# A change to a kernel

A Trainium2 kernel in raw Bass. Each change is traced through the code before it is run; then its result is given, and at the end why.

## The inputs

From the reference program:

~~~python
D_MODEL = 1024
BATCH = 1
SEQ = 512
DEPTH = 1
DEC_BATCH = 8
DEC_SEQ = 4
PAST_LEN = 256
PAGE_SIZE = 128
HEAD_DIM = 64
N_HEADS_FOX = 8
N_HEADS_DIL = 8
W_FOX = N_HEADS_FOX * HEAD_DIM
W_DIL = N_HEADS_DIL * HEAD_DIM
D_MIX = W_FOX + W_DIL
N_IN = 3 * W_FOX + 3 * W_DIL + N_HEADS_FOX
DIL_CONFIGS = ((128, 1), (512, 4), (2048, 16))
MAX_WINDOW = 2048
Q_BLOCK = 128
N_BUCKETS = 32
MAX_DISTANCE = 2048
N_KEYS = 128
N_EXPERTS = N_KEYS * N_KEYS
PEER_HEADS = 8
PEER_TOPK = 16
D_QUERY = 256
PEER_BLOCK = 256
RMS_EPS = 1e-6
FORGET_BIAS_INIT = 3.0
kernel_name = "hymba_fox_dilated_peer_step"
_drawn_inputs = setup_inputs
def setup_inputs(seed: int = 0) -> dict:
    key = jax.random.key(seed)
    ks = jax.random.split(key, 24)
    f32 = jnp.float32
    n_pages = PAST_LEN // PAGE_SIZE
    n_used = DEC_BATCH * n_pages
    n_pool = n_used + max(1, n_used // 4)
    win_buf = min(MAX_WINDOW, PAST_LEN)
    def nrm(k, shape, scale):
        return jax.random.normal(k, shape, f32) * scale
    return {
        "x_prompt": nrm(ks[0], (BATCH, SEQ, D_MODEL), 1.0),
        "x_sample": nrm(ks[1], (DEC_BATCH, DEC_SEQ, D_MODEL), 1.0),
        "cache_k_fox": nrm(ks[2], (DEPTH, n_pool, PAGE_SIZE, N_HEADS_FOX, HEAD_DIM), 1.0),
        "cache_v_fox": nrm(ks[3], (DEPTH, n_pool, PAGE_SIZE, N_HEADS_FOX, HEAD_DIM), 1.0),
        "cache_logf_fox": jax.nn.log_sigmoid(FORGET_BIAS_INIT + nrm(ks[4], (DEPTH, n_pool, PAGE_SIZE, N_HEADS_FOX), 1.0)),
        "cache_k_win": nrm(ks[5], (DEPTH, DEC_BATCH, win_buf, N_HEADS_DIL, HEAD_DIM), 1.0),
        "cache_v_win": nrm(ks[6], (DEPTH, DEC_BATCH, win_buf, N_HEADS_DIL, HEAD_DIM), 1.0),
        "page_table": jax.random.permutation(ks[7], n_pool)[:n_used].reshape(DEC_BATCH, n_pages).astype(jnp.int32),
        "g_attn": 1.0 + nrm(ks[8], (DEPTH, D_MODEL), 0.02),
        "w_in": nrm(ks[9], (DEPTH, D_MODEL, N_IN), D_MODEL ** -0.5),
        "b_fgate": FORGET_BIAS_INIT + nrm(ks[10], (DEPTH, N_HEADS_FOX), 0.1),
        "g_out_fox": 1.0 + nrm(ks[11], (DEPTH, W_FOX), 0.02),
        "g_out_dil": 1.0 + nrm(ks[12], (DEPTH, W_DIL), 0.02),
        "w_out": nrm(ks[13], (DEPTH, D_MIX, D_MODEL), D_MIX ** -0.5),
        "rel_bias": nrm(ks[14], (N_BUCKETS, N_HEADS_DIL), 0.5),
        "g_ffn": 1.0 + nrm(ks[15], (DEPTH, D_MODEL), 0.02),
        "w_query": nrm(ks[16], (DEPTH, D_MODEL, PEER_HEADS * D_QUERY), D_MODEL ** -0.5),
        "sub_keys": nrm(ks[17], (DEPTH, 2, N_KEYS, D_QUERY // 2), (D_QUERY // 2) ** -0.5),
        "u_experts": nrm(ks[18], (DEPTH, N_EXPERTS, D_MODEL), D_MODEL ** -0.5),
        "v_experts": nrm(ks[19], (DEPTH, N_EXPERTS, D_MODEL), (PEER_HEADS * PEER_TOPK) ** -0.5),
        "g_final": 1.0 + nrm(ks[20], (D_MODEL,), 0.02),
    }
def setup_inputs(seed=0):
    import zlib
    import numpy as np
    out = dict(_drawn_inputs(seed))
    spreads = {}
    factors = {'g_out_fox': 16.925, 'g_out_dil': 17.678, 'g_ffn': 30.288, 'g_final': 8.715}
    for name, (base, spread) in spreads.items():
        noise = np.random.default_rng([zlib.crc32(name.encode()), seed]).standard_normal(out[name].shape)
        drawn = base * np.exp(spread * noise) if base else spread * noise
        out[name] = jnp.asarray(drawn.astype(out[name].dtype))
    for name, factor in factors.items():
        out[name] = (out[name] * factor).astype(out[name].dtype)
    return out
~~~

## The kernel

This version passes the check below. Parts that the changes do not touch are left out, as marked.

~~~python
import math
import numpy as np
import concourse.bass as bass
from concourse import mybir
from contextlib import ExitStack
F32 = mybir.dt.float32
F32R = mybir.dt.float32r
U32 = mybir.dt.uint32
BF16 = mybir.dt.bfloat16
ACT = mybir.ActivationFunctionType
ALU = mybir.AluOpType
AX = mybir.AxisListType
P = 128
D = 1024
KD = D // P
SEQ, DEC_B, DEC_S, PAST = 512, 8, 4, 256
PAGE = 128
NS = DEC_B * DEC_S
NT = SEQ + NS
TT = SEQ // P + 1
NTP = TT * P
# ... lines 22 to 31 left out
TD = SEQ - P
# ... lines 33 to 39 left out
SR = NSLOT // SG
ROW = SG + 1
def rows(t):
    return P if t < TT - 1 else NS
def build(nc, A, O):
    ctx = ExitStack()
    persistent = ExitStack()
    def sem(name):
        return ctx.enter_context(nc.semaphore(name))
    def sb(stack, name, shape, dt=F32, side="left"):
        return stack.enter_context(nc.sbuf_tensor(name, shape, dt, side=side))
    def ps(stack, name, shape):
        return stack.enter_context(nc.psum_tensor(name, shape, F32))
# ... lines 53 to 58 left out
    with ctx:
# ... lines 60 to 65 left out
        mid_hi = sb(persistent, "mid_hi", [P, KD, NT], F32R)
        mid_lo = sb(persistent, "mid_lo", [P, KD, NT], F32R)
        mstat = sb(persistent, "mstat", [P, TT, 2])
        rows_done = sem("rows_done")
        tiles_done = sem("tiles_done")
        passed = sem("passed")
        brief_sems, late_sems = [], []
        def brief(name):
            brief_sems.append(nc.alloc_semaphore(name=name))
            return brief_sems[-1]
        def late_sem(name):
            late_sems.append(nc.alloc_semaphore(name=name))
            return late_sems[-1]
# ... lines 79 to 103 stand in the diff
            def clear(dve):
                nc.vector.memset(stat[:], 1.0).then_inc(cleared, 1)
            def mean(dve, g):
                a, b = GROUPS[g]
                dve.wait_ge(squared, b)
                nc.vector.tensor_scalar(stat[:, a:b], stat[:, a:b], 1.0 / D, EPS, ALU.mult, ALU.add).then_inc(meaned, 1)
            def invert(dve, g):
# ... lines 111 to 125 stand in the diff
                                        hi[:, k0:k0 + 4, t * P:t * P + r].bitcast(F32), ALU.subtract).then_inc(split_lo, 1)
            def first_group(dve):
                mean(dve, 0)
                invert(dve, 0)
            def scaled_rows(dve):
                row(dve, 0)
                row(dve, 1)
                mean(dve, 1)
                half_split_lo(dve, 0)
                half_split_lo(dve, 1)
                invert(dve, 1)
                for t in range(2, TT):
                    row(dve, t)
                    half_split_lo(dve, 2 * t - 2)
# ... lines 140 to 150 stand in the diff
                        for k in range(4):
                            d = (n % 2 * 4 + k) * P
# ... lines 153 to 159 stand in the diff
                count[0] += 1
                ins.then_inc(chain, 1)
                dve.wait_ge(chain, count[0])
            link(nc.vector.reciprocal(root, root))
            link(nc.vector.tensor_tensor(tmp, root, root, ALU.mult))
            link(nc.vector.tensor_tensor(tmp, tmp, x, ALU.mult))
            link(nc.vector.tensor_scalar(tmp, tmp, -0.5, 1.5, ALU.mult, ALU.add))
            return nc.vector.tensor_tensor(x, root, tmp, ALU.mult)
        def mm3(out, a_hi, a_lo, b_hi, b_lo, first, last):
            nc.tensor.matmul(out, a_hi, b_hi, start=first, stop=False)
            nc.tensor.matmul(out, a_hi, b_lo, start=False, stop=False)
            return nc.tensor.matmul(out, a_lo, b_hi, start=False, stop=last)
        def token_rows_product(st, tag, xhi, xlo, w, wld, w_dram, widths, evacuate, acc):
            w_tiles = len(widths)
            whi = sb(st, tag + "_whi", [P, 2, KD, max(widths)], F32R)
            wlo = sb(st, tag + "_wlo", [P, 2, KD, max(widths)], F32R)
            hi_done, lo_done, mm_done, out_done = (brief(f"{tag}_{n}") for n in ("hi_done", "lo_done", "mm_done", "out_done"))
            def on_sync(sp):
                for chunk in range(2, w_tiles):
                    sp.wait_ge(lo_done, chunk - 1)
                    sp.dma_start(w[:, chunk % 2, :, :widths[chunk]], w_dram[chunk]).then_inc(wld[chunk % 2], 16)
            def on_scalar(act, chunks=range(w_tiles)):
                for chunk in chunks:
                    act.wait_ge(wld[chunk % 2], 16 * (chunk // 2 + 1))
                    if chunk >= 2:
                        act.wait_ge(mm_done, (chunk - 1) * TT)
                    u, n = chunk % 2, widths[chunk]
                    nc.scalar.activation(whi[:, u, :, :n], w[:, u, :, :n], ACT.Copy).then_inc(hi_done, 1)
            def split_lo(dve, chunk):
                dve.wait_ge(hi_done, chunk + 1)
                u, n = chunk % 2, widths[chunk]
                nc.vector.tensor_tensor(wlo[:, u, :, :n], w[:, u, :, :n], whi[:, u, :, :n].bitcast(F32),
                                        ALU.subtract).then_inc(lo_done, 1)
            def first_on_vector(dve):
                dve.sem_inc(out_done, TT)
# ... lines 195 to 220 left out
        xhi = sb(proj, "xhi", [P, KD, NTP], F32R)
        xlo = sb(proj, "xlo", [P, KD, NTP], F32R)
# ... lines 223 to 226 left out
        with ExitStack() as st:
            x_in = sb(st, "x_in", [P, TT, D])
            gain = sb(st, "a_gain", [P, D])
            sq = sb(st, "a_sq", [P, D])
            xr = sb(st, "a_rows", [P, 2, D])
            stat, root, rtmp = (sb(st, "a_" + n, [P, TT]) for n in ("stat", "root", "rtmp"))
# ... lines 233 to 236 left out
            tp = [ps(st, f"a_tp{i}", [P, 4, P]) for i in range(3)]
            x_ld = [brief(f"x_ld{t}") for t in range(TT)]
            t_ld, t_clr, t_mm, t_ev, gain_ld, ident_ld = (brief("t_" + n) for n in ("ld", "clr", "mm", "ev", "gain", "ident"))
            n_sems = [brief("a_" + n) for n in NORM_SEMS]
            block = st.enter_context(nc.Block())
            @block.sync
            def _(sp):
# ... lines 244 to 247 left out
                sp.dma_start(gain[:], A["g_attn_row"].broadcast_to([P, D])).then_inc(gain_ld, 16)
# ... lines 249 to 257 left out
            @block.gpsimd
            def _(pool):
                nc.gpsimd.memset(xhi[:, :, NT:].bitcast(F32), 0.0)
                nc.gpsimd.memset(xlo[:, :, NT:].bitcast(F32), 0.0)
            def source(t):
# ... lines 263 to 269 stand in the diff
                    act.wait_ge(x_ld[t], 16)
                norm["statistics"](act, arrived)
                norm["split_hi"](act)
            @block.vector
            def _(dve):
                nc.vector.memset(relw[:], 0.0).then_inc(t_clr, 1)
                norm["clear"](dve)
                def gain_here():
                    dve.wait_ge(gain_ld, 16)
                def rows_of_bias():
                    dve.wait_ge(t_mm, 2)
                    nc.vector.tensor_scalar(brow[:, :SEQ], bp[:, :SEQ], SCALE8, None, ALU.mult).then_inc(t_ev, 1)
                    nc.vector.tensor_scalar(brow[:, SEQ:], bp[:, SEQ:], SCALE8, None, ALU.mult).then_inc(t_ev, 1)
                norm["first_group"](dve)
# ... lines 284 to 287 left out
            def _(pe):
                pe.wait_ge(ident_ld, 16)
                norm["turn"](pe, range(1))
                pe.wait_ge(t_ld, 48)
                nc.tensor.matmul(bp[:, :SEQ], relw[:], onehot[:, :SEQ], start=True, stop=True).then_inc(t_mm, 1)
                nc.tensor.matmul(bp[:, SEQ:], relw[:], onehot[:, SEQ:], start=True, stop=True).then_inc(t_mm, 1)
                norm["turn"](pe, range(1, TT))
# ... lines 295 to 304 left out
        with ExitStack() as st:
            w = w_qk
            whi = sb(st, "pwhi", [P, 2, KD, P], F32R)
            wlo = sb(st, "pwlo", [P, 2, KD, P], F32R)
# ... lines 309 to 313 left out
            hi_done, lo_done, mm_done, ev_done, kt_done, kn_done, k_out = (
# ... lines 315 to 327 left out
            def project_on_scalar(act):
                act.sem_inc(ev_done, 2)
                def split(m, u):
                    act.wait_ge(wld[u], 16 * m + 16)
                    act.wait_ge(mm_done, 2 * m + u + 1)
                    nc.scalar.activation(whi[:, u], w[:, u], ACT.Copy).then_inc(hi_done, 1)
                def turn(m, last):
# ... lines 335 to 364 left out
            def project_on_vector(dve):
# ... lines 366 to 368 left out
                def split(m, u):
                    dve.wait_ge(hi_done, 2 * m + u + 1)
                    nc.vector.tensor_tensor(wlo[:, u], w[:, u], whi[:, u].bitcast(F32), ALU.subtract).then_inc(lo_done, 1)
                def turn(m, last):
                    if last:
                        v_split_first(dve)
                    else:
                        split(m + 1, 0)
                    dve.wait_ge(ev_done, 2 * m + 4)
                    nc.vector.tensor_copy(qkT[:, 2 * m + 1, :], kz[:]).then_inc(kcopied, 1)
                    if not last:
                        split(m + 1, 1)
                        keep_k(dve, m)
# ... lines 382 to 739 left out
            def _(sp):
                project_on_sync(sp)
                values_on_sync(sp)
                attend_on_sync(sp)
            @block.gpsimd
            def _(pool):
                project_on_gpsimd(pool)
                attend_on_gpsimd(pool)
            @block.scalar
            def _(act):
                project_on_scalar(act)
                values_on_scalar(act)
                attend_on_scalar(act)
            @block.tensor
            def _(pe):
                project_on_tensor(pe)
                values_on_tensor(pe)
                attend_on_tensor(pe)
            @block.vector
            def _(dve):
                project_on_vector(dve)
                values_on_vector(dve)
                attend_on_vector(dve)
# ... lines 763 to 766 left out
        with ExitStack() as st:
# ... lines 768 to 791 left out
            def _(pool):
                nc.gpsimd.memset(qd[1][:], 0.0).then_inc(s["clear"], 1)
                pool.wait_ge(s["clear"], 3)
                spread_queries(1)
            @block.sync
            def _(sp):
                for u in range(2):
                    sp.dma_start(w_out[:, u], A["w_out"][u]).then_inc(w_out_loaded[u], 16)
                sp.dma_start(hmask[:], A["head_mask"]).then_inc(s["consts"], 16)
                sp.dma_start(sel[:], A["row_select"]).then_inc(s["consts"], 16)
                for b in range(DEC_B):
                    sp.wait_ge(s["s_mm"], b // GB + 1)
                    sp.dma_start(kc[:, b], A["k_win"][b]).then_inc(kwin[b // GB], 16)
                for b in range(DEC_B):
                    sp.wait_ge(s["pv"], b // GB + 1)
                    sp.dma_start(vc[:, b], A["v_win"][b].rearrange("(i p) n -> p i n", p=P)).then_inc(vwin[b // GB], 16)
# ... lines 808 to 815 left out
                nc.vector.tensor_copy(mstat[:, 0:TT - 1], stats.rearrange("p (t k) -> p t k", k=2)).then_inc(s["stat"], 1)
# ... lines 817 to 856 left out
                nc.vector.tensor_tensor(full_s[:], turned_o, gO[:].unsqueeze(2).broadcast_to([P, KD, NS]), ALU.mult).then_inc(s["turn"], 1)
# ... lines 858 to 860 left out
            def _(act):
                for i in range(4):
# ... lines 863 to 865 left out
                    nc.scalar.activation(E[:, i % 2], L[:, i % 2], ACT.Exp, bias=negm[:, i:i + 1], scale=-1.0,
                                         accum_out=den[:, i:i + 1]).then_inc(s["e"], 1)
# ... lines 868 to 871 left out
                for kind in range(2):
                    act.wait_ge(s["oev"], kind + 1)
                    nc.scalar.activation(sq_s[:], o_s[:, kind * 512:(kind + 1) * 512], ACT.Square,
                                         accum_out=mstat[:NS, TT - 1, kind:kind + 1]).then_inc(s["stat"], 1)
# ... lines 876 to 879 left out
            def _(pe):
# ... lines 881 to 937 left out
                last.then_inc(s["turn"], 1)
# ... lines 939 to 951 left out
        x2r = sb(tables, "x2r", [P, 2, D])
        query = ExitStack()
        x2hi, x2lo = mid_hi, mid_lo
        UR = 4
        uw = sb(query, "uw", [P, UR, KD, P])
        uhi = sb(query, "uhi", [P, 2, KD, P], F32R)
        ulo = sb(query, "ulo", [P, 2, KD, P], F32R)
        ge = sb(query, "gelu_out", [P, 2, TD])
        iota = sb(query, "iota", [P, P])
        pick = ExitStack()
# ... lines 962 to 964 left out
        slotT = sb(pick, "slotT", [P, 3, TD])
        early = ExitStack()
        w_q = sb(early, "qw", [P, 2, KD, P])
        keys = sb(early, "keys", [P, 2, NK])
        w_q_loaded = [sem(f"q_wld{u}") for u in range(2)]
        keys_loaded = sem("q_c")
        q_hi = sb(early, "qwhi", [P, 2, KD, P], F32R)
# ... lines 972 to 977 stand in the diff
            gain = sb(st, "f_gain", [P, D])
            whi = sb(st, "po_whi", [P, 2, KD, CW], F32R)
            wlo = sb(st, "po_wlo", [P, 2, KD, CW], F32R)
            partial = sb(st, "po_partial", [P, 2, CW])
            mroot, mtmp = (sb(st, "m_" + n, [P, TT, 2]) for n in ("root", "tmp"))
# ... lines 983 to 989 stand in the diff
            f_sems = [late_sem("f_" + n) for n in NORM_SEMS]
            block = st.enter_context(nc.Block())
            def source(t):
# ... lines 993 to 999 stand in the diff
                sp.dma_start(h[:NS, TT - 1, :], A["x_sample"]).then_inc(h_loaded, 16)
                sp.dma_start(gain[:], A["g_ffn_row"].broadcast_to([P, D])).then_inc(gain_ld, 16)
                for chunk in range(2, CHUNKS):
                    sp.wait_ge(lo_done, chunk - 1)
                    sp.dma_start(w_out[:, chunk % 2], A["w_out"][chunk]).then_inc(w_out_loaded[chunk % 2], 16)
                for u in range(2):
                    sp.dma_start(w_q[:, u], A["w_query"][u]).then_inc(w_q_loaded[u], 16)
                sp.dma_start(keys[:], A["sub_keys"]).then_inc(keys_loaded, 16)
                for r in range(UR):
                    sp.dma_start(uw[:, r], A["u_experts"][r]).then_inc(u_load[r], 16)
            @block.scalar
            def _(act):
                def split(chunk):
                    act.wait_ge(w_out_loaded[chunk % 2], 16 * (chunk // 2 + 1))
                    if chunk >= 2:
                        act.wait_ge(mm_done, (chunk - 1) * TT)
                    nc.scalar.activation(whi[:, chunk % 2], w_out[:, chunk % 2], ACT.Copy).then_inc(hi_done, 1)
                split(0)
                split(1)
                act.wait_ge(m_mean, 1)
                nc.scalar.activation(mroot[:], mstat[:], ACT.Sqrt).then_inc(m_root, 1)
                split(2)
                split(3)
# ... lines 1023 to 1047 stand in the diff
                split(0)
                split(1)
                dve.wait_ge(m_root, 1)
# ... lines 1051 to 1124 stand in the diff
        def hidden_gelu(act, m, i, store=True):
            act.wait_ge(h_mm, m + 3)
            act.wait_ge(ge_stored[i], (m - i) * 8 + 16)
            nc.scalar.activation(ge[:, i], hp[i][:, :TD], ACT.Gelu).then_inc(gelu_done, 1)
            if not store:
                return
            act.wait_ge(gelu_done, m + 3)
            act.dma_start(gelu_dram[:, bass.ds(m, 1)].rearrange("p i t -> p (i t)"), ge[:, i]).then_inc(ge_stored[i], 16)
        RT = 4
        QX, GX = 16, 8
        MIX = QX - 3
        NI = NCH // 2
        GTI = (NK - RT * NH - QX - GX) // NI
        G0 = RT * NH + QX
        assert G0 + GTI * NI + GX == NK and GTI % 2 == 0 and QX % 2 == 0 and GX % 2 == 0 and RT % 2 == 0
        table_prep = sem("table_prep")
        table_spread = sem("table_spread")
# ... lines 1142 to 1145 left out
        gathered = [sem(f"gathered{b}") for b in range(LOOK)]
# ... lines 1147 to 1151 left out
        TAIL = FIRST_DOTS + IN_TURNS
        assert PAIR_ROWS == LOOK and 0 < LAST_DOTS <= 3 * (GX - 3)
        names = ("tr", "trev", "cut", "oh", "dist", "first", "mm", "ev", "x2p", "tab", "dot", "act")
        gs = {n: sem("g_" + n) for n in names}
        u_table, v_table = A["u_rows"], A["v_experts"].rearrange("n p d -> (n p) d")
        def request(pool, n):
            row, b = divmod(n, ROW)
# ... lines 1159 to 1171 left out
        def last_fetch(pool, t):
            row, b = divmod(TAIL + t, ROW)
# ... lines 1174 to 1182 left out
        with ExitStack() as st:
            w = w_q
            whi, wlo = q_hi, q_lo
# ... lines 1186 to 1205 left out
            with ExitStack() as scores:
                zp = ps(scores, "qzp", [P, 2, SEQ])
                sp_ = ps(scores, "qsp", [P, 8, NK])
            gate = ExitStack()
            gp = [ps(gate, f"ggp{i}", [P, 4, P]) for i in range(2)]
            x2p = ps(gate, "x2p", [P, 2, D])
            tp = gp[0][:].rearrange("p a n -> p (a n)")[:, :TD]
            wld = w_q_loaded
            names = ("hi", "lo", "mm", "ev", "smm", "sev", "read", "topk", "exin", "ex", "sum", "chain", "clr")
            qs = {n: sem("q_" + n) for n in names}
            qs["c"] = keys_loaded
            def route_on_sync(sp):
                sp.dma_start(iota[:], A["iota"]).then_inc(qs["c"], 16)
                assert RT % UR == 0 and QX % UR == 0
# ... lines 1220 to 1232 stand in the diff
                    cols = slice(g * SR, (g + 1) * SR)
                    sp.dma_start(spread_idx[NS * g:NS * (g + 1), :, 0], sample_idx[:, cols]).then_inc(table_spread, 16)
                for e in range(MIX + UR, MIX + UR + 2):
                    u_fetch(sp, RT * NH + e, e % UR)
                sp.wait_ge(table_prep, 3)
                for g in range(SG):
                    cols = slice(g * SR, (g + 1) * SR)
                    sp.dma_start(spread_gate[NS * g:NS * (g + 1), :, 0], GG[:NS, TT - 1, cols]).then_inc(table_spread, 16)
                for e in range(MIX + UR + 2, QX + UR):
# ... lines 1242 to 1264 stand in the diff
                            request(pool, n)
# ... lines 1266 to 1272 stand in the diff
                def split(n, u, j):
                    act.wait_ge(wld[u], 16 * j + 16)
                    act.wait_ge(qs["mm"], n + 1)
                    nc.scalar.activation(whi[:, u], w[:, u], ACT.Copy).then_inc(qs["hi"], 1)
                def turn(j, last):
                    for u in range(2):
                        n = 2 * j + u
                        act.wait_ge(qs["mm"], n + 3)
# ... lines 1281 to 1288 stand in the diff
                        nc.scalar.activation(sc[:NS, u, TT - 1], sp_[:NS, TT - 1], ACT.Copy).then_inc(qs["sev"], 1)
# ... lines 1290 to 1311 stand in the diff
                    if e >= MIX:
                        act.wait_ge(gs["tr"], e - MIX + 1)
                        nc.scalar.activation(slotT[:, e - MIX], tp, ACT.Copy).then_inc(gs["trev"], 1)
# ... lines 1315 to 1321 stand in the diff
                        pe.wait_ge(qs["lo"], n + 3)
                        pe.wait_ge(qs["ev"], n + 1)
                        for k in range(KD):
                            for f in range(2):
                                last = mm3(zp[:, f, :HALF], whi[:, u, k], wlo[:, u, k],
# ... lines 1327 to 1333 stand in the diff
                        for t in range(TT):
                            r = rows(t)
                            last = nc.tensor.matmul(sp_[:r, t], qT[:, u, t * P:t * P + r], keys[:, u],
# ... lines 1337 to 1344 stand in the diff
                        pe.wait_ge(qs["ev"], 2 * NH + 1)
                        pe.wait_ge(table_prep, (2, 2, 3)[i])
                        if i:
                            pe.wait_ge(gs["trev"], i)
                        for t in range(TDT):
                            last = nc.tensor.transpose(tp[:, t * P:(t + 1) * P], (I1, I2, GG)[i][:, t + 1], ident[:])
                        last.then_inc(gs["tr"], 1)
            def route_on_vector(dve):
                nc.vector.memset(sc[:], 0.0).then_inc(qs["clr"], 1)
                dve.sem_inc(qs["read"], 1)
# ... lines 1355 to 1358 left out
                with dve.Fori(0, NH) as j:
# ... lines 1360 to 1375 left out
                    dve.sem_inc(qs["read"], 1)
# ... lines 1377 to 1426 left out
                nc.vector.tensor_copy(first[:].unsqueeze(2), heads[:, :, 0:1]).then_inc(qs["sum"], 1)
# ... lines 1428 to 1437 left out
                nc.vector.tensor_reduce(sm[:], heads, axis=AX.X, op=ALU.add).then_inc(qs["sum"], 1)
# ... lines 1439 to 1445 left out
        RING, AHEAD = 4, 2
# ... lines 1447 to 1461 left out
        MID, FREED, SEAM, UNUSED = 17024, 63552, 99904, 162112
# ... lines 1463 to 1486 left out
        def load_v(sp, m):
            to, landed, _ = v_place(m)
# ... lines 1489 to 1496 left out
        def load_gates(sp, m, n):
            where, landed, _, _ = gates_of(m)
# ... lines 1499 to 1543 left out
        GR = CH // 4
        groups = [(u, r) for u in range(2) for r in range(GR)]
# ... lines 1546 to 1564 left out
            def turn(pair, half, last):
                j = 2 * pair + half
                def group(i):
                    pe.wait_ge(gs["oh"], j * N2 + i + 1)
                    if i % 2:
                        pe.wait_ge(gs["first"], j * N2 // 2 + i // 2 + 1 + GR // 2)
                    pe.wait_ge(gs["ev"], j * N2 + i + 1)
                    for k in range(4):
                        last = nc.tensor.matmul(gp[i % 2][:, k], oh[:, i % RING, k], og[:, i % RING, k], start=True, stop=True)
                    last.then_inc(gs["mm"], 1)
                interleave(lambda i, part: hidden_product(pe, G0 + GTI * j + i, i % 2, (part,)), group)
# ... lines 1576 to 1585 left out
                nc.gpsimd.tensor_copy(chunkT[:, u], slotT[:, :, bass.ds((2 * j + u) * CH, CH)]).then_inc(gs["cut"], 1)
# ... lines 1587 to 1739 left out
            def turn(pair, half, last):
                j = 2 * pair + half
                for i in range(GTI):
                    u_fetch(sp, G0 + GTI * j + i + UR, slot(half, i))
                    if i:
                        store_hidden(sp, G0 + GTI * j + i - 1, (i - 1) % 2)
                store_hidden(sp, G0 + GTI * j + GTI - 1, (GTI - 1) % 2)
# ... lines 1747 to 1785 left out
                    nc.vector.tensor_tensor(h[:rows(t), t], h[:rows(t), t], source, ALU.add).then_inc(ns["sum"], 1)
                def gain(t, cols=slice(0, D)):
                    nc.vector.tensor_tensor(gained[:rows(t), t, cols], h[:rows(t), t, cols], gf[:rows(t), cols], ALU.mult).then_inc(ns["gain"], 1)
# ... lines 1789 to 1791 left out
                    nc.vector.tensor_scalar(ssq[:, a:b], ssq[:, a:b], 1.0 / D, EPS, ALU.mult, ALU.add).then_inc(ns["mean"], 1)
# ... lines 1793 to 1817 left out
                    nc.vector.tensor_tensor(h[:, LAST, cols], h[:, LAST, cols], va[2][:, f], ALU.add).then_inc(ns["sum"], 1)
# ... lines 1819 to 1824 left out
                nc.vector.tensor_scalar(ssq[:, a:a + 1], ssq[:, a:a + 1], 1.0 / D, EPS, ALU.mult, ALU.add).then_inc(ns["mean"], 1)
# ... lines 1826 to 1965 left out
            def _(sp):
                route_on_sync(sp)
                gate_on_sync(sp)
                value_on_sync(sp)
                final_on_sync(sp)
            @block.gpsimd
            def _(pool):
                route_on_gpsimd(pool)
                gate_on_gpsimd(pool)
                value_on_gpsimd(pool)
            @block.scalar
            def _(act):
                route_on_scalar(act)
                gate_on_scalar(act)
                value_on_scalar(act)
                final_on_scalar(act)
            @block.tensor
            def _(pe):
                route_on_tensor(pe)
                gate_on_tensor(pe)
                value_on_tensor(pe)
            @block.vector
            def _(dve):
                route_on_vector(dve)
                gate_on_vector(dve)
                value_on_vector(dve)
                final_on_vector(dve)
# ... lines 1993 to 2011 left out
    kind = np.zeros((2, 2 * NH), np.float32)
# ... lines 2013 to 2037 left out
    onehot, kind = bias_row_constants()
# ... lines 2039 to 2069 left out
    A = {k[3:]: nc.dram_tensor(k, a.shape, mybir.dt.from_np(a.dtype), kind="ExternalInput").ap() for k, a in arrays.items()}
# ... lines 2071 to 2080 left out
~~~

## The check

Each version is built for the chip and then run in the instruction-level simulator with its race detector on. The run must end, and the outputs must be finite and agree with the reference within bounds. A version can fail by a data race, a semaphore race, a deadlock, NaN or inf, wrong values, a read of memory that it has not written, or a refusal by the build. The simulator fills memory that was never written with NaN and refuses most reads of bytes that still belong to an earlier tile.

## Change 1, to the kernel above

~~~diff
--- before.py
+++ after.py
@@ -79,25 +79,26 @@
         def settle(eng):
             eng.sem_inc(passed, 1)
         NORM_SEMS = ("cleared", "squared", "meaned", "rooted", "inverted", "rowed", "turned", "split_hi", "split_lo", "chain")
-        def pipelined_norm(sems, source, row_of, slot_tiles, gain, stat, root, rtmp, sq, tp, hi, lo):
+        def pipelined_norm(sems, source, row_of, order, gain, stat, root, rtmp, sq, tp, hi, lo, GROUPS=((0, 3), (3, TT))):
             cleared, squared, meaned, rooted, inverted, rowed, turned, split_hi, split_lo, chain = sems
-            GROUPS = ((0, 3), (3, TT))
             HALVES = 2 * TT
-            def statistics(act, arrived):
-                for g, (a, b) in enumerate(GROUPS):
-                    for t in range(a, b):
+            def statistics(act, arrived, groups=range(len(GROUPS))):
+                for g in groups:
+                    a, b = GROUPS[g]
+                    for at in range(a, b):
+                        t = order[at]
                         r = rows(t)
-                        arrived(t)
-                        if t == 0:
+                        arrived(at)
+                        if at == 0:
                             act.wait_ge(cleared, 1)
                         else:
-                            act.wait_ge(squared, t)
-                        nc.scalar.activation(sq[:r], source(t), ACT.Square, accum_out=stat[:r, t:t + 1]).then_inc(squared, 1)
+                            act.wait_ge(squared, at)
+                        nc.scalar.activation(sq[:r], source(t), ACT.Square, accum_out=stat[:r, at:at + 1]).then_inc(squared, 1)
                     act.wait_ge(meaned, g + 1)
                     nc.scalar.activation(root[:, a:b], stat[:, a:b], ACT.Sqrt).then_inc(rooted, 1)
-            def half_split_hi(act):
-                for n in range(HALVES):
-                    t, k0 = n // 2, n % 2 * 4
+            def half_split_hi(act, halves=range(HALVES)):
+                for n in halves:
+                    t, k0 = order[n // 2], n % 2 * 4
                     r = rows(t)
                     act.wait_ge(turned, n + 1)
                     nc.scalar.activation(hi[:, k0:k0 + 4, t * P:t * P + r], tp[n % 3][:, :, :r], ACT.Copy).then_inc(split_hi, 1)
@@ -111,15 +112,16 @@
                 a, b = GROUPS[g]
                 dve.wait_ge(rooted, g + 1)
                 rsqrt_refined(dve, stat[:, a:b], root[:, a:b], rtmp[:, a:b], chain, 4 * g).then_inc(inverted, 1)
-            def row(dve, t):
-                g = 0 if t < GROUPS[0][1] else 1
+            def row(dve, at):
+                t = order[at]
+                g = sum(at >= b for _, b in GROUPS)
                 dve.wait_ge(inverted, g + 1)
-                if t >= 2:
-                    dve.wait_ge(turned, 2 * (t - 1))
+                if at >= 2:
+                    dve.wait_ge(turned, 2 * (at - 1))
                 r = rows(t)
-                nc.vector.scalar_tensor_tensor(row_of(t), source(t), stat[:r, t:t + 1], gain[:r], ALU.mult, ALU.mult).then_inc(rowed, 1)
+                nc.vector.scalar_tensor_tensor(row_of(t), source(t), stat[:r, at:at + 1], gain[:r], ALU.mult, ALU.mult).then_inc(rowed, 1)
             def half_split_lo(dve, n):
-                t, k0 = n // 2, n % 2 * 4
+                t, k0 = order[n // 2], n % 2 * 4
                 r = rows(t)
                 dve.wait_ge(split_hi, n + 1)
                 nc.vector.tensor_tensor(lo[:, k0:k0 + 4, t * P:t * P + r], tp[n % 3][:, :, :r],
@@ -140,11 +142,12 @@
                     half_split_lo(dve, 2 * t - 1)
                 half_split_lo(dve, HALVES - 2)
                 half_split_lo(dve, HALVES - 1)
-            def turn(pe, tiles):
-                for t in tiles:
+            def turn(pe, positions):
+                for at in positions:
+                    t = order[at]
                     r = rows(t)
-                    pe.wait_ge(rowed, t + 1)
-                    for n in (2 * t, 2 * t + 1):
+                    pe.wait_ge(rowed, at + 1)
+                    for n in (2 * at, 2 * at + 1):
                         if n >= 3:
                             pe.wait_ge(split_hi, n - 2)
                             pe.wait_ge(split_lo, n - 2)
@@ -153,7 +156,8 @@
                             last = nc.tensor.transpose(tp[n % 3][:, k, :r], row_of(t)[:, d:d + P], ident[:r, :r])
                         last.then_inc(turned, 1)
             return dict(statistics=statistics, split_hi=half_split_hi, clear=clear, first_group=first_group,
-                        scaled_rows=scaled_rows, turn=turn, mean=mean, invert=invert, row=row, split_lo=half_split_lo)
+                        scaled_rows=scaled_rows, turn=turn, mean=mean, invert=invert, row=row, split_lo=half_split_lo,
+                        hi=split_hi, lo=split_lo)
         def rsqrt_refined(dve, x, root, tmp, chain, start=0):
             count = [start]
             def link(ins):
@@ -263,7 +267,7 @@
                 return x_in[:rows(t), t]
             def row_of(t):
                 return xr[:rows(t), t % 2]
-            norm = pipelined_norm(n_sems, source, row_of, (0, 1), gain, stat, root, rtmp, sq, tp, xhi, xlo)
+            norm = pipelined_norm(n_sems, source, row_of, range(TT), gain, stat, root, rtmp, sq, tp, xhi, xlo)
             @block.scalar
             def _(act):
                 def arrived(t):
@@ -972,6 +976,29 @@
         q_lo = sb(early, "qwlo", [P, 2, KD, P], F32R)
         u_load = [sem(f"u_load{i}") for i in range(UR)]
         x2r_spread = sem("x2r_spread")
+        EARLY, hidden = 2, ExitStack()
+        hp = [ps(hidden, f"hp{i}", [P, SEQ]) for i in range(2)]
+        ge_stored = [sem(f"ge_stored{i}") for i in range(2)]
+        u_hi, u_lo, h_mm, gelu_done = (sem(n) for n in ("u_hi", "u_lo", "h_mm", "gelu_done"))
+        def u_fetch(sp, m, r):
+            sp.wait_ge(u_lo, m + 3 - UR)
+            sp.dma_start(uw[:, r], A["u_experts"][m]).then_inc(u_load[r], 16)
+        def u_split_hi(act, m, i, r):
+            act.wait_ge(u_load[r], (m - r) * (16 // UR) + 16)
+            act.wait_ge(h_mm, m + 1)
+            nc.scalar.activation(uhi[:, i], uw[:, r], ACT.Copy).then_inc(u_hi, 1)
+        def u_split_lo(pool, m, i, r):
+            pool.wait_ge(u_hi, m + 1)
+            nc.gpsimd.tensor_tensor(ulo[:, i], uw[:, r], uhi[:, i].bitcast(F32), ALU.subtract).then_inc(u_lo, 1)
+        def hidden_product(pe, m, i, parts=(0, 1)):
+            if 0 in parts:
+                pe.wait_ge(u_lo, m + 3)
+                pe.wait_ge(gelu_done, m + 1)
+            for k in range(parts[0] * KD // 2, (parts[-1] + 1) * KD // 2):
+                last = mm3(hp[i][:, :TD], uhi[:, i, k], ulo[:, i, k], x2hi[:, k, P:SEQ], x2lo[:, k, P:SEQ],
+                           k == 0, k == KD - 1)
+            if 1 in parts:
+                last.then_inc(h_mm, 1)
         with ExitStack() as st:
             CW = 256
             CHUNKS = D // CW
@@ -983,7 +1010,10 @@
             stat, root, rtmp = (sb(st, "f_" + n, [P, TT]) for n in ("stat", "root", "rtmp"))
             sq = sb(st, "f_sq", [P, D])
             xr = sb(st, "f_rows", [P, 2, D])
-            acc = [ps(st, f"po_acc{t}", [P, 2, CW]) for t in range(TT)]
+            acc = [hp[i][:].rearrange("p (a n) -> p a n", a=2) for i in range(2)] + [ps(st, f"po_acc{t}", [P, 2, CW]) for t in range(2, TT)]
+            OUT_ORDER = (1, 2, 3, 0, 4)
+            PRODUCTS = [(c, at) for c in range(2) for at in range(TT)] + [(2, 0), (2, 1), (3, 0), (3, 1)] + [(c, at) for at in range(2, TT) for c in (2, 3)]
+            COMPLETE = [PRODUCTS.index((3, at)) for at in range(TT)]
             tp = [ps(st, f"f_tp{i}", [P, 4, P]) for i in range(3)]
             hi_done, lo_done, mm_done, half_out, out_done, gain_ld, m_mean, m_root, m_chain, m_inv, q_split = (
                 late_sem("po_" + n) for n in ("hi", "lo", "mm", "half", "out", "gain", "m_mean", "m_root", "m_chain", "m_inv", "q_split"))
@@ -993,7 +1023,8 @@
                 return h[:rows(t), t]
             def row_of(t):
                 return x2r[:, 0] if t == 0 else x2r[:NS, 1] if t == TT - 1 else xr[:, t % 2]
-            norm = pipelined_norm(f_sems, source, row_of, (1, 2), gain, stat, root, rtmp, sq, tp, x2hi, x2lo)
+            norm = pipelined_norm(f_sems, source, row_of, OUT_ORDER, gain, stat, root, rtmp, sq, tp, x2hi, x2lo,
+                                  ((0, 2), (2, 3), (3, TT)))
             @block.sync
             def _(sp):
                 sp.dma_start(h[:, 0:TT - 1, :], A["x_prompt"].rearrange("(t p) d -> p t d", p=P)).then_inc(h_loaded, 16)
@@ -1023,25 +1054,39 @@
                 for u in range(2):
                     act.wait_ge(w_q_loaded[u], 16)
                     nc.scalar.activation(q_hi[:, u], w_q[:, u], ACT.Copy).then_inc(q_split, 1)
-                def arrived(t):
-                    act.wait_ge(out_done, (CHUNKS - 1) * TT + t + 1)
-                norm["statistics"](act, arrived)
-                norm["split_hi"](act)
+                act.sem_inc(gelu_done, 2)
+                for m in range(EARLY):
+                    u_split_hi(act, m, m, m)
+                def arrived(at):
+                    act.wait_ge(out_done, COMPLETE[at] + 1)
+                norm["statistics"](act, arrived, range(2))
+                norm["split_hi"](act, range(6))
+                norm["statistics"](act, arrived, range(2, 3))
+                norm["split_hi"](act, range(6, 2 * TT))
+            @block.gpsimd
+            def _(pool):
+                for u in range(2):
+                    pool.wait_ge(q_split, u + 1)
+                    nc.gpsimd.tensor_tensor(q_lo[:, u], w_q[:, u], q_hi[:, u].bitcast(F32), ALU.subtract)
+                pool.sem_inc(u_lo, 2)
+                for m in range(EARLY):
+                    u_split_lo(pool, m, m, m)
             @block.vector
             def _(dve):
                 def split(chunk):
                     dve.wait_ge(hi_done, chunk + 1)
                     nc.vector.tensor_tensor(wlo[:, chunk % 2], w_out[:, chunk % 2], whi[:, chunk % 2].bitcast(F32),
                                             ALU.subtract).then_inc(lo_done, 1)
-                def add_to_h(chunk, t):
+                def add_to_h(n):
+                    chunk, at = PRODUCTS[n]
+                    t = OUT_ORDER[at]
                     r = rows(t)
                     cols = slice(chunk * CW, (chunk + 1) * CW)
-                    n = chunk * TT + t
                     dve.wait_ge(mm_done, n + 1)
-                    nc.vector.scalar_tensor_tensor(partial[:r, n % 2], acc[t][:r, 0], mstat[:r, t, 0:1], h[:r, t, cols],
+                    nc.vector.scalar_tensor_tensor(partial[:r, n % 2], acc[n % TT][:r, 0], mstat[:r, t, 0:1], h[:r, t, cols],
                                                    ALU.mult, ALU.add).then_inc(half_out, 1)
                     dve.wait_ge(half_out, n + 1)
-                    nc.vector.scalar_tensor_tensor(h[:r, t, cols], acc[t][:r, 1], mstat[:r, t, 1:2], partial[:r, n % 2],
+                    nc.vector.scalar_tensor_tensor(h[:r, t, cols], acc[n % TT][:r, 1], mstat[:r, t, 1:2], partial[:r, n % 2],
                                                    ALU.mult, ALU.add).then_inc(out_done, 1)
                 nc.vector.tensor_scalar(mstat[:], mstat[:], 1.0 / (NH * HD), EPS, ALU.mult, ALU.add).then_inc(m_mean, 1)
                 norm["clear"](dve)
@@ -1051,74 +1096,62 @@
                 rsqrt_refined(dve, mstat[:], mroot[:], mtmp[:], m_chain).then_inc(m_inv, 1)
                 dve.wait_ge(m_inv, 1)
                 dve.wait_ge(h_loaded, 32)
-                for chunk in range(CHUNKS - 1):
-                    for t in range(TT):
-                        if t == 2 and chunk >= 1:
-                            split(chunk + 1)
-                        add_to_h(chunk, t)
-                add_to_h(CHUNKS - 1, 0)
-                for u in range(2):
-                    dve.wait_ge(q_split, u + 1)
-                    nc.vector.tensor_tensor(q_lo[:, u], w_q[:, u], q_hi[:, u].bitcast(F32), ALU.subtract)
-                add_to_h(CHUNKS - 1, 1)
-                add_to_h(CHUNKS - 1, 2)
+                for n in range(COMPLETE[1] + 1):
+                    if n in (7, 10):
+                        split(2 if n == 7 else 3)
+                    add_to_h(n)
                 norm["mean"](dve, 0)
-                add_to_h(CHUNKS - 1, 3)
                 norm["invert"](dve, 0)
                 dve.wait_ge(gain_ld, 16)
                 norm["row"](dve, 0)
-                add_to_h(CHUNKS - 1, 4)
+                add_to_h(14)
                 norm["row"](dve, 1)
-                norm["mean"](dve, 1)
-                norm["row"](dve, 2)
+                add_to_h(15)
                 norm["split_lo"](dve, 0)
                 norm["split_lo"](dve, 1)
+                norm["mean"](dve, 1)
                 norm["invert"](dve, 1)
-                for t in range(3, TT):
-                    norm["row"](dve, t)
-                    norm["split_lo"](dve, 2 * t - 4)
-                    norm["split_lo"](dve, 2 * t - 3)
-                for n in range(2 * TT - 4, 2 * TT):
+                add_to_h(16)
+                norm["row"](dve, 2)
+                norm["split_lo"](dve, 2)
+                norm["split_lo"](dve, 3)
+                add_to_h(17)
+                add_to_h(18)
+                norm["split_lo"](dve, 4)
+                norm["split_lo"](dve, 5)
+                add_to_h(19)
+                norm["mean"](dve, 2)
+                norm["invert"](dve, 2)
+                norm["row"](dve, 3)
+                norm["row"](dve, 4)
+                for n in range(6, 2 * TT):
                     norm["split_lo"](dve, n)
             @block.tensor
             def _(pe):
-                for chunk in range(CHUNKS):
-                    pe.wait_ge(lo_done, chunk + 1)
-                    for t in range(TT):
-                        cols = slice(t * P, t * P + rows(t))
-                        if chunk:
-                            pe.wait_ge(out_done, (chunk - 1) * TT + t + 1)
-                        for kind in range(2):
-                            for k in range(4 * kind, 4 * kind + 4):
-                                last = mm3(acc[t][:rows(t), kind], mid_hi[:, k, cols], mid_lo[:, k, cols],
-                                           whi[:, chunk % 2, k], wlo[:, chunk % 2, k], k == 4 * kind, k == 4 * kind + 3)
-                        last.then_inc(mm_done, 1)
-                norm["turn"](pe, range(TT))
+                pe.sem_inc(h_mm, 2)
+                for n, (chunk, at) in enumerate(PRODUCTS):
+                    t = OUT_ORDER[at]
+                    cols = slice(t * P, t * P + rows(t))
+                    if at == 0:
+                        pe.wait_ge(lo_done, chunk + 1)
+                    if n >= TT:
+                        pe.wait_ge(out_done, n - TT + 1)
+                    for kind in range(2):
+                        for k in range(4 * kind, 4 * kind + 4):
+                            last = mm3(acc[n % TT][:rows(t), kind], mid_hi[:, k, cols], mid_lo[:, k, cols],
+                                       whi[:, chunk % 2, k], wlo[:, chunk % 2, k], k == 4 * kind, k == 4 * kind + 3)
+                    last.then_inc(mm_done, 1)
+                    if n in (15, 16, 18):
+                        norm["turn"](pe, ((15, 16, 18).index(n),))
+                pe.wait_ge(out_done, 16)
+                pe.wait_ge(norm["hi"], 6)
+                pe.wait_ge(norm["lo"], 6)
+                hidden_product(pe, 0, 0)
+                norm["turn"](pe, (3, 4))
+                pe.wait_ge(out_done, 17)
+                hidden_product(pe, 1, 1)
         nc.clear_and_free_semaphores(brief_sems + late_sems)
         nc.all_engine_barrier()
-        hidden = ExitStack()
-        hp = [ps(hidden, f"hp{i}", [P, SEQ]) for i in range(2)]
-        ge_stored = [sem(f"ge_stored{i}") for i in range(2)]
-        u_hi, u_lo, h_mm, gelu_done = (sem(n) for n in ("u_hi", "u_lo", "h_mm", "gelu_done"))
-        def u_fetch(sp, m, r):
-            sp.wait_ge(u_lo, m + 3 - UR)
-            sp.dma_start(uw[:, r], A["u_experts"][m]).then_inc(u_load[r], 16)
-        def u_split_hi(act, m, i, r):
-            act.wait_ge(u_load[r], (m - r) * (16 // UR) + 16)
-            act.wait_ge(h_mm, m + 1)
-            nc.scalar.activation(uhi[:, i], uw[:, r], ACT.Copy).then_inc(u_hi, 1)
-        def u_split_lo(pool, m, i, r):
-            pool.wait_ge(u_hi, m + 1)
-            nc.gpsimd.tensor_tensor(ulo[:, i], uw[:, r], uhi[:, i].bitcast(F32), ALU.subtract).then_inc(u_lo, 1)
-        def hidden_product(pe, m, i, parts=(0, 1)):
-            if 0 in parts:
-                pe.wait_ge(u_lo, m + 3)
-                pe.wait_ge(gelu_done, m + 1)
-            for k in range(parts[0] * KD // 2, (parts[-1] + 1) * KD // 2):
-                last = mm3(hp[i][:, :TD], uhi[:, i, k], ulo[:, i, k], x2hi[:, k, P:SEQ], x2lo[:, k, P:SEQ],
-                           k == 0, k == KD - 1)
-            if 1 in parts:
-                last.then_inc(h_mm, 1)
         def store_hidden(sp, m, i):
             sp.wait_ge(gelu_done, m + 3)
             sp.dma_start(gelu_dram[:, bass.ds(m, 1)].rearrange("p i t -> p (i t)"), ge[:, i]).then_inc(ge_stored[i], 16)
@@ -1220,13 +1253,15 @@
                 for g in range(1, SG):
                     sp.dma_start(x2r[NS * g:NS * (g + 1), 1], x2r[:NS, 1]).then_inc(x2r_spread, 16)
                 sp.dma_start(slot_sum[:], A["slot_sum"]).then_inc(x2r_spread, 16)
+                for r in range(EARLY):
+                    u_fetch(sp, UR + r, r)
                 with sp.Fori(0, NH - 1) as j:
                     for u in range(2):
                         sp.wait_ge(qs["lo"], 2 * j + u + 3)
                         sp.dma_start(w[:, u], A["w_query"][2 * j + 2 + u]).then_inc(wld[u], 16)
                     for r in range(RT):
-                        u_fetch(sp, RT * j + UR + r, r % UR)
-                for e in range(MIX + UR):
+                        u_fetch(sp, RT * j + UR + EARLY + r, (EARLY + r) % UR)
+                for e in range(EARLY, MIX + UR):
                     u_fetch(sp, RT * NH + e, e % UR)
                 sp.wait_ge(table_prep, 2)
                 for g in range(SG):
@@ -1242,23 +1277,22 @@
                     u_fetch(sp, RT * NH + e, e % UR)
             def route_on_gpsimd(pool):
                 pool.sem_inc(qs["lo"], 4)
-                pool.sem_inc(u_lo, 2)
                 def split(n, u):
                     pool.wait_ge(qs["hi"], n + 1)
                     nc.gpsimd.tensor_tensor(wlo[:, u], w[:, u], whi[:, u].bitcast(F32), ALU.subtract).then_inc(qs["lo"], 1)
                 def turn(j, last):
                     for u in range(2):
-                        u_split_lo(pool, RT * j + 2 + u, u, (2 + u) % UR)
+                        u_split_lo(pool, RT * j + EARLY + 2 + u, u, (EARLY + 2 + u) % UR)
                         if not last:
                             split(2 * j + 2 + u, u)
                     for i in range(2, RT):
-                        u_split_lo(pool, RT * j + 2 + i, i % 2, (2 + i) % UR)
-                u_split_lo(pool, 0, 0, 0)
-                u_split_lo(pool, 1, 1, 1)
+                        u_split_lo(pool, RT * j + EARLY + 2 + i, i % 2, (EARLY + 2 + i) % UR)
+                for u in range(2):
+                    u_split_lo(pool, EARLY + u, u, (EARLY + u) % UR)
                 with pool.Fori(0, NH - 1) as j:
                     turn(j, False)
                 turn(NH - 1, True)
-                for e in range(QX - 1):
+                for e in range(EARLY, QX - 1):
                     u_split_lo(pool, RT * NH + e + 2, e % 2, (e + 2) % UR)
                     if e == QX - 3:
                         for n in range(SG):
@@ -1266,7 +1300,6 @@
             def route_on_scalar(act):
                 act.sem_inc(qs["ev"], 1)
                 act.sem_inc(qs["sev"], 1)
-                act.sem_inc(gelu_done, 2)
                 act.sem_inc(ge_stored[0], 16)
                 act.sem_inc(ge_stored[1], 16)
                 act.wait_ge(qs["clr"], 1)
@@ -1281,8 +1314,8 @@
                         act.wait_ge(qs["smm"], n + 1)
                         nc.scalar.activation(qT[:, u].rearrange("p (a b) -> p a b", a=2), zp[:, :, :HALF],
                                              ACT.Copy).then_inc(qs["ev"], 1)
-                        u_split_hi(act, RT * j + 2 + u, u, (2 + u) % UR)
-                        hidden_gelu(act, RT * j + u, u)
+                        u_split_hi(act, RT * j + EARLY + 2 + u, u, (EARLY + 2 + u) % UR)
+                        hidden_gelu(act, RT * j + EARLY + u, u)
                         act.wait_ge(qs["smm"], n + 3)
                         act.wait_ge(qs["read"], j + 1)
                         nc.scalar.activation(sc[:, u, 0:TT - 1], sp_[:, 0:TT - 1], ACT.Copy)
@@ -1290,22 +1323,23 @@
                         if not last:
                             split(n + 2, u, j + 1)
                     for i in range(2, RT):
-                        u_split_hi(act, RT * j + 2 + i, i % 2, (2 + i) % UR)
-                        hidden_gelu(act, RT * j + i, i % 2)
+                        u_split_hi(act, RT * j + EARLY + 2 + i, i % 2, (EARLY + 2 + i) % UR)
+                        hidden_gelu(act, RT * j + EARLY + i, i % 2)
                 act.sem_inc(qs["hi"], 2)
-                u_split_hi(act, 0, 0, 0)
-                u_split_hi(act, 1, 1, 1)
+                for u in range(2):
+                    u_split_hi(act, EARLY + u, u, (EARLY + u) % UR)
+                    hidden_gelu(act, u, u)
                 with act.Fori(0, NH - 1) as j:
                     turn(j, False)
                 turn(NH - 1, True)
-                for e in range(QX):
+                for e in range(EARLY, QX):
                     if e < QX - 1:
                         u_split_hi(act, RT * NH + e + 2, e % 2, (e + 2) % UR)
                     hidden_gelu(act, RT * NH + e, e % 2)
-                    if e < 2:
+                    if e < EARLY + 2:
                         act.wait_ge(qs["sev"], 2 * NH + 1)
                         act.wait_ge(x2r_spread, 16 * SG)
-                        nc.scalar.activation(x2p[:, e], x2r[:, e], ACT.Copy).then_inc(gs["x2p"], 1)
+                        nc.scalar.activation(x2p[:, e - EARLY], x2r[:, e - EARLY], ACT.Copy).then_inc(gs["x2p"], 1)
                     if e == MIX:
                         act.wait_ge(qs["exin"], 1)
                         nc.scalar.activation(GG[:], GG[:], ACT.Exp).then_inc(qs["ex"], 1)
@@ -1315,7 +1349,6 @@
             def route_on_tensor(pe):
                 pe.sem_inc(qs["mm"], 2)
                 pe.sem_inc(qs["smm"], 2)
-                pe.sem_inc(h_mm, 2)
                 with pe.Fori(0, NH) as j:
                     for u in range(2):
                         n = 2 * j + u
@@ -1327,7 +1360,7 @@
                                            x2hi[:, k, f * HALF:(f + 1) * HALF], x2lo[:, k, f * HALF:(f + 1) * HALF],
                                            k == 0, k == KD - 1)
                         last.then_inc(qs["mm"], 1)
-                        hidden_product(pe, RT * j + u, u)
+                        hidden_product(pe, RT * j + EARLY + u, u)
                         pe.wait_ge(qs["ev"], n + 2)
                         pe.wait_ge(qs["sev"], n + 1)
                         pe.wait_ge(qs["c"], 32)
@@ -1337,8 +1370,8 @@
                                                     start=True, stop=True)
                         last.then_inc(qs["smm"], 1)
                     for i in range(2, RT):
-                        hidden_product(pe, RT * j + i, i % 2)
-                for e in range(QX):
+                        hidden_product(pe, RT * j + EARLY + i, i % 2)
+                for e in range(EARLY, QX):
                     hidden_product(pe, RT * NH + e, e % 2)
                     if e >= MIX:
                         i = e - MIX
~~~

### Trace

1. Hunks in order.
- `pipelined_norm` gains `order` and `GROUPS` and drops `slot_tiles`. `stat` columns and semaphore counts go by position `at`; data columns go by tile `t`.
- `statistics` and `half_split_hi` take ranges. `row`, `half_split_lo` and `turn` are indexed through `order`. The dict exports `hi` and `lo`.
- The first norm call passes `range(TT)`.
- `hp`, `ge_stored`, `u_hi`, `u_lo`, `h_mm`, `gelu_done` and the u helpers move ahead of the output-projection block.
- `acc` becomes two `hp` views plus three banks. `OUT_ORDER`, `PRODUCTS` and `COMPLETE` are new.
- The f norm uses three groups, (0,2), (2,3), (3,5).
- Scalar: early u splits, then `statistics` and `split_hi` in pieces. Pool: `q_lo` and the u_lo splits. Vector: a new order. Tensor: products by `n`, early turns and two hidden products.
- The route block shifts its u indices by `EARLY` = 2.

2. PSUM space. `hp` takes 2 banks, `acc` 3 more, `tp` 3, so 8 in all. `[P, 2, 256]` fp32 is 2 KiB, which is exactly the `hp` bank that it views. It fits.

3. Product list, with TT = 5: n 0–4 chunk 0, 5–9 chunk 1, 10 (2,0), 11 (2,1), 12 (3,0), 13 (3,1), 14 (2,2), 15 (3,2), 16 (2,3), 17 (3,3), 18 (2,4), 19 (3,4). `COMPLETE` = [12, 13, 15, 17, 19]. Vector calls `add_to_h` for 0..13 and then 14 to 19 in rising order, so `out_done` n+1 means product n is evacuated. PE reuses `acc[n % TT]` after `out_done` ≥ n−4, that is after product n−5 has been read. That is ordered.

4. Are the weight slots safe? Scalar `split(2)` waits `mm_done` ≥ 5, past every reader of chunk 0, and `split(3)` waits ≥ 10. Vector takes `split(2)` before n = 7 and `split(3)` before n = 10. PE needs `lo_done` ≥ 3 at n = 10 and ≥ 4 at n = 12. Product 9 asks only `out_done` ≥ 5, so nothing is circular here.

5. `x2hi` is `mid_hi`: does a split overwrite columns still being multiplied? Position 0 is tile 1, whose last product is n = 12; its transposes follow n = 15 on PE, where matmuls complete in program order. Position 2 (tile 3) ends at 15 and turns after 18. Positions 3 and 4 turn after 19. The remaining products read only tiles 0 and 4. The split columns are disjoint from those.

6. Hidden products read `x2hi[:, k, P:SEQ]`, tiles 1–3, which are halves 0–5. The lines `pe.wait_ge(norm["hi"], 6)` and `pe.wait_ge(norm["lo"], 6)` cover them. `hp[0]` was last used by product 15 (`out_done` 16) and `hp[1]` by 16 (`out_done` 17); both waits are present. The key `hi` holds the semaphore, since the function is named `half_split_hi`.

7. Early u work: `h_mm` starts at 2 by PE, so scalar waits ≥ 1 and ≥ 2 pass. `u_load[0]` and `u_load[1]` need 16. Pool raises `u_lo` to 2, then 3 and 4; the hidden products wait 3 and 4, and `gelu_done` is 2. `q_lo` on Pool is an SBUF subtract of the same kind as `ulo`, and it waits `q_split`. Legal, with its inputs loaded.

8. Row slots: position 2 writes `xr[1]`, used by position 0, after `turned` ≥ 2. `g = sum(at >= b ...)` gives 0, 0, 1, 2, 2. `chain` starts at 0, 4, 8 with four links each, so the counts hold.

9. Now Scalar against Vector in the norm. Scalar runs `norm["statistics"](act, arrived, range(2))` and only then `norm["split_hi"](act, range(6))`. Group 0: squares at 0 and 1 wait `out_done` ≥ 13 and 14, then `meaned` ≥ 1, then Sqrt gives `rooted` 1. Group 1: at = 2 waits `out_done` ≥ 16, and `squared` becomes 3. Then comes `act.wait_ge(meaned, g + 1)` with g = 1, so `meaned` ≥ 2.

10. Who supplies the second `meaned`? Only `mean(dve, 1)` does. Vector after n = 13: `mean` 0 (`squared` ≥ 2, `meaned` = 1), `invert` 0, `row` 0, `add_to_h(14)`, `row` 1, `add_to_h(15)` (`out_done` = 16), then `norm["split_lo"](dve, 0)`, `norm["split_lo"](dve, 1)`, and only after those `norm["mean"](dve, 1)`.

11. Can `split_lo(0)` pass? It does `dve.wait_ge(split_hi, 1)`. The only increment of `split_hi` is in `half_split_hi` on Scalar, which stands behind the wait for `meaned` ≥ 2. So Vector waits for `split_hi` 1, Scalar waits for `meaned` 2, and each increment lies behind the other's wait. The old order had `mean` 1 ahead of `split_lo` 0, and this diff moved it behind.

12. Could another increment release either one? `NORM_SEMS` are per norm (`f_sems`), and the first norm uses `n_sems`. No `sem_inc` on `meaned` or `split_hi` appears in the printed lines. PE meanwhile finishes product 15 and turn 0, then 16 and turn 1, where half 3 waits `split_hi` ≥ 1 and stops as well. The cycle holds on every schedule.

13. Route block, briefly. Fetches m = 4, 5 come first, then `RT*j + 6 + r` into slot (2 + r) % 4, then e from 2. Splits `4j + 4 + u` and hidden products `4j + 2 + u` run consecutively. Gelu of m = 0 and 1 precedes the loop. `x2p[:, e - EARLY]` covers e = 2 and 3. The counts agree, though they are never reached.

14. Weighing: buffers, banks and counts close. The one fault is the ring between Scalar and Vector over `meaned` 2 and `split_hi` 1, certain and met in the output-projection block before any output is written. The forecast is a hang.

Verdict before the run: it deadlocks (chance of passing: 3 in 100).

### Result

The version deadlocked.

~~~text
DeadlockException: Deadlock detected!
simulate(): machine quiescent with 22 timeline(s) still parked — deadlock:
  core 0 I-3350: parked on SemWait { wait: SyncWait { sync_type: semaphore, id: 228, ant_name: Some("f_meaned"), wait_mode: sem_ge_imm, wait_value: Some(2), wait_reg: None }, receive_overhead_ns: 8 }
  core 0 I-3496: parked on SemWait { wait: SyncWait { sync_type: semaphore, id: 233, ant_name: Some("f_split_hi"), wait_mode: sem_ge_imm, wait_value: Some(1), wait_reg: None }, receive_overhead_ns: 7 }
[cut]
~~~

## Trying a fix

Step 11 found this ring. I-3350 is Scalar waiting for `f_meaned` 2 and I-3496 is Vector waiting for `f_split_hi` 1; the rest is cut. The repair must put `norm["mean"](dve, 1)` before `norm["split_lo"](dve, 0)`, which keeps the early statistics group.

~~~diff
--- before.py
+++ after.py
@@ -1108,7 +1108,7 @@
                 norm["row"](dve, 1)
                 add_to_h(15)
+                norm["mean"](dve, 1)
                 norm["split_lo"](dve, 0)
                 norm["split_lo"](dve, 1)
-                norm["mean"](dve, 1)
                 norm["invert"](dve, 1)
                 add_to_h(16)
~~~

`mean` 1 waits for `squared` 3, whose square needs only `out_done` 16, already supplied by `add_to_h(15)`. Scalar then gets `meaned` 2, roots group 1 and issues the hi splits; `invert` 1 still follows. Halves 3 to 5, products 17 to 19 and group 2 then close without a ring. No count or space changes. The risk is a fault in the shifted route block or the left-out lines, which the deadlock hid. Chance of passing: 86 in 100.

The patched version passed the check.

The run confirms the swap on the simulator; the patched version was not run on a chip. It cures the fault by restoring the earlier order, and undoes only that line's move. `split_lo` 0 and 1 now stand behind `mean` 1. The forecast's "must" is too strong: Scalar could instead split halves 0 and 1 before group 1's statistics, which also breaks the ring. The forecast's "needs only `out_done` 16" is false: that square also waits for `squared` 2, which group 0's squares supply.

## Why change 1 failed

The deciding rule comes from the code: each engine's waits block what its own stream holds behind them. In the passing kernel Scalar also finished its statistics before its splits, but Vector issued `norm["mean"](dve, 1)` ahead of `norm["split_lo"](dve, 0)`, so no ring existed. The Trainium skill's page on debugging hangs names an unsatisfiable set of semaphore waits as a cause, so a chip would hang too; the chip case was not run.

The trace in hindsight. The forecast of a hang was right. Steps 9 to 11 decided it, and they hold; step 12 closed the escape, since nothing else printed raises either semaphore. Step 13 was brief: it judged the route block's counts partly beside left-out lines, and the failing run does not show that block being reached. Step 14's "before any output is written" is not shown either: the earlier blocks have left-out lines, which may store outputs. The patched version leaves the banks, the row slots, the early hidden products and the shifted indices unchanged and passes, so those doubts are settled as far as the simulator goes.

To carry over. When a change reorders calls on any engine, list the waits and increments of every engine involved in stream order. Check that no wait depends, directly or through other engines, on an increment that can come only after that wait has passed.
